# A change to a kernel

A Trainium2 kernel in Tile for eight cores. Each change is traced through the code before it is run; then its result is given, and at the end why.

## The inputs

From the reference program:

~~~python
D_MODEL = 2048
BATCH = 1
SEQ = 1024
DEPTH = 1
ATT_HEADS = 16
ATT_KV_HEADS = 2
ATT_HEAD_DIM = 64
ATT_GROUP = ATT_HEADS // ATT_KV_HEADS
ATT_WIDTH = ATT_HEADS * ATT_HEAD_DIM
ATT_KV_WIDTH = ATT_KV_HEADS * ATT_HEAD_DIM
WINDOW = 128
BLOCK = 128
ROPE_THETA = 10000.0
GLA_HEADS = 4
GLA_WIDTH = D_MODEL // 2
GLA_KEY_WIDTH = GLA_WIDTH // 2
GLA_DK = GLA_KEY_WIDTH // GLA_HEADS
GLA_DV = GLA_WIDTH // GLA_HEADS
GLA_RANK = 16
GLA_NORMALIZER = 16.0
GLA_CHUNK = 16
MIX_WIDTH = ATT_WIDTH + GLA_WIDTH
SPLIT_SIZES = (ATT_WIDTH, ATT_KV_WIDTH, ATT_KV_WIDTH, ATT_WIDTH,
               GLA_KEY_WIDTH, GLA_KEY_WIDTH, GLA_WIDTH, GLA_WIDTH, GLA_RANK)
IN_WIDTH = sum(SPLIT_SIZES)
DN_ALPHA = (2.0 * DEPTH) ** 0.25
DN_BETA = (8.0 * DEPTH) ** -0.25
LN_EPS = 1e-5
RMS_EPS = 1e-5
kernel_name = "hymba_swa_sink_gla_deepnorm"
_first_inputs = setup_float32
_narrow_inputs = setup_float32
~~~

The reference program's inputs, by name, type and shape, before any split over the cores:

~~~text
x: bfloat16 [1, 1024, 2048]
w_in: bfloat16 [1, 2048, 5392]
w_gk_up: bfloat16 [1, 16, 512]
b_gk: bfloat16 [1, 512]
attn_sinks: bfloat16 [1, 16]
gla_norm_w: bfloat16 [1, 256]
w_out: bfloat16 [1, 2048, 2048]
ln_g: bfloat16 [1, 2048]
ln_b: bfloat16 [1, 2048]
~~~

## The kernel

This version passes the check below.

~~~python
import numpy as np
import ml_dtypes
import concourse.bass as bass
import concourse.tile as tile
from concourse import mybir
from concourse.libnrt import (
    PhysicalAddress,
    get_dma_mask_from_physical,
    logical_to_physical_core_id,
)
BF = mybir.dt.bfloat16
F32 = mybir.dt.float32
AF = mybir.ActivationFunctionType
ALU = mybir.AluOpType
AX = mybir.AxisListType
ALPHA = 2.0 ** 0.25
LN_EPS = 1e-5
RMS_EPS = 1e-5
NEG = -30000.0
CLAMP = 1e34
NB = 4
KT = 16
SUB = 32
def input_shard_spec():
    g = ("core_b", "hbm")
    return {
        "w_gk_up": (None, None, g),
        "b_gk": (None, g),
        "attn_sinks": (None, g),
        "w_out": (None, None, g),
        "ln_g": (None, g),
        "ln_b": (None, g),
    }
def _constants():
    p = np.arange(128)
    cols = []
    cols.append(np.eye(128))
    q, j = p[:, None], p[None, :]
    prev = np.where(j > q, 0.0, NEG)
    cur = np.where(j <= q, 0.0, NEG)
    cols.append(np.concatenate([prev, cur], 1))
    t, i = p[:, None], p[None, :]
    w = -1.0 / 16.0
    ref = (np.arange(128) // SUB) * SUB + SUB // 2 - 1
    c_a = w * ((t <= i).astype(float) - (t <= ref[None, :]))
    c_c = w * (t <= i)
    c_e = np.full((128, 2), w)
    cols += [c_a, c_c, c_e]
    for s in range(128 // SUB):
        r = s * SUB + SUB // 2 - 1
        cols.append(w * ((t <= r).astype(float) - (t <= i)))
    cols.append(w * (t > i))
    cols.append((t <= i).astype(float))
    packed = np.concatenate(cols, 1).astype(np.float32)
    half = 32
    inv = 1.0 / (10000.0 ** (np.arange(half, dtype=np.float32) * 2.0 / 64))
    ang = np.arange(1024, dtype=np.float32)[:, None] * inv[None, :].astype(np.float32)
    sc = 8.0 ** -0.5
    c, s = np.cos(ang) * sc, np.sin(ang) * sc
    rope = np.concatenate([c, c, -s, s], 1)
    same = np.concatenate([np.ones((1024, 64)), np.zeros((1024, 64))], 1)
    rope = np.concatenate([rope, same], 0)
    per_half = np.zeros((2, 128, 257), np.float32)
    per_half[0, :, 0:128] = NEG
    per_half[0, :, 128:256] = cur
    per_half[1, :, 0:256] = np.concatenate([prev, cur], 1)
    per_half[1, :, 256] = 1.0
    bf = ml_dtypes.bfloat16
    return packed.astype(bf), rope.astype(bf), per_half.reshape(256, 257).astype(bf)
O_ID, O_MASK, O_C1, O_C2, O_CL, O_TRI = 0, 128, 384, 642, 1154, 1282
CW = 1410
def _bc(ap, dim, n):
    shape = list(ap.shape)
    shape[dim] = n
    return ap.broadcast_to(shape)
def _send(tc, cc, sem, sends_of, per):
    for arm in tc.SwitchCoreId([mybir.EngineType.Pool], n=256):
        logical = arm.logical
        r = logical % 8
        node = arm.node_id_4 & 1
        sends = sends_of(r)
        targets = [logical_to_physical_core_id(logical - r + t, node, trn_type="TRN2") for _, _, t in sends]
        masks = [get_dma_mask_from_physical(arm.pa.phys, t) for t in targets]
        taken, transfers = 0, [None] * len(targets)
        for n in sorted(range(len(targets)), key=lambda n: bin(masks[n]).count("1")):
            free = [e for e in range(16) if (masks[n] & ~taken) >> e & 1][:per]
            assert len(free) == per
            use = sum(1 << e for e in free)
            taken |= use
            pa = PhysicalAddress.from_phys(targets[n])
            transfers[n] = bass.RemoteDMATransfer(
                dma_engine_mask=use,
                srcs=[sends[n][0]],
                dsts=[bass.Dst(sends[n][1], rid=pa.rid, pnc=pa.pnc, write_sem=sem.sem)],
            )
        cc.remote_dma_fused(transfers)
def kernel(tc, ins, outs):
    nc = tc.nc
    x, w_in, out = ins["x"], ins["w_in"], outs[0]
    packed, rope, per_half = _constants()
    d_const = nc.inline_tensor(packed, name="k_const")
    d_rope = nc.inline_tensor(rope, name="k_rope")
    d_half = nc.inline_tensor(per_half, name="k_half")
    pid = nc.partition_id()
    hf = pid // 4
    g = pid % 4
    kvh = g // 2
    odd = pid % 2
    with (
        tc.sbuf_pool(name="persist", bufs=1) as P,
        tc.sbuf_pool(name="work", bufs=2) as W,
        tc.psum_pool(name="ps", bufs=3) as PS,
    ):
        def bank(tag, shape, dt=F32):
            return PS.tile(shape, dt, name=tag, tag=tag, bufs={"mm": 2, "gl": 3, "at": 3}[tag])
        CH = [(0, 2), (2, 4), (4, 6), (6, 8), (8, 10), (10, 12), (12, 14), (14, 16)]
        chunk_of = {k: (c, k - lo) for c, (lo, hi) in enumerate(CH) for k in range(lo, hi)}
        xT = [P.tile([128, hi - lo, 512], BF, name=f"xT{lo}") for lo, hi in CH]
        w1a = [P.tile([128, hi - lo, 272], BF, name=f"w1a{lo}") for lo, hi in CH]
        w1v = [P.tile([128, hi - lo, 256], BF, name=f"w1v{lo}") for lo, hi in CH]
        w2a = [P.tile([128, 8, 320], BF, name=f"w2a{c}") for c in range(2)]
        w2b = [P.tile([128, 8, 512], BF, name=f"w2b{c}") for c in range(2)]
        wo = [P.tile([128, 8, 512], BF, name=f"wo{c}") for c in range(2)]
        cst = P.tile([128, CW], BF, name="cst")
        rp = P.tile([128, 2, NB, 128], BF, name="rp")
        hfc = P.tile([128, 257], BF, name="hfc")
        wup = P.tile([17, 128], BF, name="wup")
        sinks = P.tile([128, 4], BF, name="sinks")
        gw = P.tile([128, 2], BF, name="gw")
        lng = P.tile([128, 512], BF, name="lng")
        lnb = P.tile([128, 512], BF, name="lnb")
        xr = P.tile([128, NB, 512], BF, name="xr")
        def xs(k, t):
            c, kk = chunk_of[k]
            return xT[c][:, kk, t * 128:(t + 1) * 128]
        warm = P.tile([128, 512], BF, name="warm")
        nc.vector.memset(warm[:], 0.0)
        wk = w_in[0].rearrange("(k p) e -> p k e", p=128)
        C_Q, C_K, C_V, C_Z = 0, 1024, 1152, 1280
        C_GQ, C_GK, C_GV, C_GZ, C_LR = 2304, 2816, 3328, 4352, 5376
        wqk = w_in[0][:, C_GQ:C_GV].rearrange("(k p) (a e) -> p k a e", p=128, a=2)
        for c, (lo, hi) in enumerate(CH):
            ks = slice(lo, hi)
            nc.sync.dma_start_transpose(out=xT[c][:], in_=x[0, bass.ds(hf * 512, 512), lo * 128:hi * 128])
            nc.sync.dma_start(out=w1v[c][:], in_=wk[:, ks, bass.ds(C_GV + g * 256, 256)])
            for a in range(2):
                nc.scalar.dma_start(out=w1a[c][:, :, a * 128:a * 128 + 128], in_=wqk[:, ks, a, bass.ds(g * 128, 128)])
            nc.gpsimd.dma_start(out=w1a[c][:, :, 256:272], in_=wk[:, ks, C_LR:C_LR + 16])
        nc.sync.dma_start(out=cst[:], in_=d_const[:, :])
        nc.gpsimd.dma_start(out=wup[0:16, :], in_=ins["w_gk_up"][0])
        nc.gpsimd.dma_start(out=wup[16:17, :], in_=ins["b_gk"][:, :])
        for c in range(2):
            ks = slice(8 * c, 8 * c + 8)
            nc.sync.dma_start(out=w2a[c][:, :, 0:256], in_=wk[:, ks, bass.ds(C_Q + g * 256, 256)])
            nc.sync.dma_start(out=w2a[c][:, :, 256:320], in_=wk[:, ks, bass.ds(C_K + odd * 128 + kvh * 64, 64)])
        nc.sync.dma_start(out=rp[:, 0], in_=d_rope[bass.ds(hf * 512, 512), :].rearrange("(t p) c -> p t c", p=128))
        nc.sync.dma_start(out=rp[:, 1], in_=d_rope[bass.ds(odd * 1024 + hf * 512, 512), :].rearrange("(t p) c -> p t c", p=128))
        nc.sync.dma_start(out=hfc[:], in_=d_half[bass.ds(hf * 128, 128), :])
        for c in range(2):
            ks = slice(8 * c, 8 * c + 8)
            nc.sync.dma_start(out=w2b[c][:, :, 0:256], in_=wk[:, ks, bass.ds(C_Z + g * 256, 256)])
            nc.sync.dma_start(out=w2b[c][:, :, 256:512], in_=wk[:, ks, bass.ds(C_GZ + g * 256, 256)])
        nc.gpsimd.dma_start(out=sinks[:], in_=ins["attn_sinks"][0:1, :].partition_broadcast(128))
        nc.gpsimd.dma_start(out=gw[:], in_=ins["gla_norm_w"][0].rearrange("(c p) -> p c", p=128), allow_slow_non_contiguous=True)
        wok = ins["w_out"][0].rearrange("(k p) e -> p k e", p=128)
        for c in range(2):
            nc.sync.dma_start(out=wo[c][:], in_=wok[:, 8 * c:8 * c + 8, :])
        nc.sync.dma_start(out=xr[:], in_=x[0, bass.ds(hf * 512, 512), bass.ds(g * 512, 512)].rearrange("(t p) c -> p t c", p=128))
        nc.sync.dma_start(out=lng[:], in_=ins["ln_g"][0:1, :].partition_broadcast(128))
        nc.sync.dma_start(out=lnb[:], in_=ins["ln_b"][0:1, :].partition_broadcast(128))
        ident = cst[:, O_ID:O_ID + 128]
        gw8 = P.tile([128, 2], F32, name="gw8")
        nc.vector.tensor_scalar(out=gw8[:], in0=gw[:], scalar1=8.0, scalar2=None, op0=ALU.mult)
        nsink = P.tile([128, 4], F32, name="nsink")
        nc.vector.tensor_scalar(out=nsink[:], in0=sinks[:], scalar1=-1.0, scalar2=None, op0=ALU.mult)
        mhalf = P.tile([128, 1], F32, name="mhalf")
        nc.gpsimd.memset(mhalf[:], -0.5)
        leps = P.tile([128, 1], F32, name="leps")
        nc.gpsimd.memset(leps[:], LN_EPS)
        hfs = P.tile([128, 1], F32, name="hfs")
        nc.vector.tensor_copy(out=hfs[:], in_=hfc[:, 256:257])
        kql = [P.tile([128, 272], BF, name=f"kql{t}") for t in range(NB)]
        vg = [P.tile([128, 256], BF, name=f"vg{t}") for t in range(NB)]
        kqT = [P.tile([128, 2, 128], BF, name=f"kqT{t}") for t in range(NB)]
        lrT = P.tile([17, 512], BF, name="lrT")
        nc.gpsimd.memset(lrT[:], 1.0)
        sp = P.tile([128, NB, 128], BF, name="sp")
        qt = [P.tile([128, 2, 128], BF, name=f"qt{t}") for t in range(NB)]
        AT = [P.tile([128, 128], BF, name=f"AT{t}") for t in range(NB)]
        L = [None] + [P.tile([128, 256], F32, name=f"L{t}") for t in range(1, NB + 1)]
        Pc = [None] + [P.tile([128, 1], F32, name=f"Pc{t}") for t in range(1, NB)]
        for t in range(NB):
            nc.gpsimd.memset(AT[t][:], 0.0)
        soft = P.tile([128, 1], F32, name="soft")
        nc.scalar.activation(out=soft[:], in_=warm[:, 0:1], func=AF.Softplus)
        kT = P.tile([128, 5, 128], BF, name="kT")
        kvx = P.tile([128, NB, 64], BF, name="kvx")
        qT = [P.tile([128, 2, 128], BF, name=f"qT{t}") for t in range(NB)]
        st = [dict() for _ in range(NB)]
        rS = P.tile([128, 256], F32, name="rS")
        yall = [P.tile([128, 4, 4, 128], BF, name=f"yall{t}") for t in range(NB)]
        sall = [P.tile([128, 4, 6], F32, name=f"sall{t}") for t in range(NB)]
        oall = [P.tile([128, 8, 512], BF, name=f"oall{t}") for t in range(NB)]
        Sb = [P.tile([128, 256], BF, name=f"Sb{t}") for t in range(NB)]
        kvr = P.tile([128, 2, 5, 64], BF, name="kvr")
        shared = [rS, kvr] + yall + sall + oall
        def phase1():
            tags = ["gl"] * 3 + ["at"] * 3 + ["mm"] * 2
            banks = [bank(tag, [128, 272 if n % 2 == 0 else 256]) for n, tag in enumerate(tags)]
            acc, accv = banks[0::2], banks[1::2]
            for _ in range(9):
                nc.tensor.matmul(acc[0][:, 0:256], lhsT=warm[:, 0:128], rhs=warm[:, 0:256], start=True, stop=True)
            for k in range(KT):
                c, kk = chunk_of[k]
                for t in (3, 0, 1, 2):
                    nc.tensor.matmul(accv[t][:], lhsT=xs(k, t), rhs=w1v[c][:, kk, :], start=k == 0, stop=k == KT - 1)
                    nc.tensor.matmul(acc[t][:], lhsT=xs(k, t), rhs=w1a[c][:, kk, :], start=k == 0, stop=k == KT - 1)
            for t in (3, 0, 1, 2):
                nc.vector.tensor_copy(out=kql[t][:], in_=acc[t][:])
                nc.scalar.copy(out=vg[t][:], in_=accv[t][:])
        def gla_t(t):
            tp = bank("gl", [128, 3, 128], BF)
            nc.tensor.transpose(tp[0:16, 2, :], kql[t][:, 256:272], ident)
            nc.tensor.transpose(tp[:, 0, :], kql[t][:, 0:128], ident)
            nc.tensor.transpose(tp[:, 1, :], kql[t][:, 128:256], ident)
            nc.vector.tensor_copy(out=lrT[0:16, t * 128:(t + 1) * 128], in_=tp[0:16, 2, :])
            nc.scalar.copy(out=kqT[t][:], in_=tp[:, 0:2, :])
        def gla_gate():
            gk = bank("gl", [128, NB, 128])
            for t in range(NB):
                nc.tensor.matmul(gk[:, t, :], lhsT=lrT[:, t * 128:(t + 1) * 128], rhs=wup[:], start=True, stop=True)
            nc.scalar.activation(out=sp[:], in_=gk[:], func=AF.Softplus, scale=-1.0)
        def gla_e(t):
            e1, e2 = bank("gl", [128, 386]), bank("gl", [128, 4, 128])
            nc.tensor.matmul(e1[:, 0:258], lhsT=sp[:, t, :], rhs=cst[:, O_C1:O_C1 + 258], start=True, stop=True)
            nc.tensor.matmul(e1[:, 258:386], lhsT=cst[:, O_CL:O_CL + 128], rhs=sp[:, t, :], start=True, stop=True)
            nc.tensor.matmul(e2[:], lhsT=sp[:, t, :], rhs=cst[:, O_C2:O_C2 + 512], start=True, stop=True)
            x1 = W.tile([128, 386], F32, name="x1")
            x2 = W.tile([128, 4, 128], F32, name="x2", tag="th")
            nc.scalar.activation(out=x1[:], in_=e1[:], func=AF.Exp)
            nc.scalar.activation(out=x2[:], in_=e2[:], func=AF.Exp)
            kt = W.tile([128, 4, 128], BF, name="kt")
            kd = W.tile([128, 128], BF, name="kd")
            nc.vector.tensor_tensor(out=kd[:], in0=x1[:, 258:386], in1=kql[t][:, 128:256], op=ALU.mult)
            nc.vector.scalar_tensor_tensor(out=qt[t][:], in0=x1[:, 0:256].rearrange("p (a b) -> p a b", a=2), scalar=CLAMP, in1=_bc(kqT[t][:, 0:1, :], 1, 2), op0=ALU.min, op1=ALU.mult)
            nc.vector.scalar_tensor_tensor(out=kt[:], in0=x2[:], scalar=CLAMP, in1=_bc(kqT[t][:, 1:2, :], 1, 4), op0=ALU.min, op1=ALU.mult)
            st[t].update(x1=x1, kt=kt, kd=kd)
        def gla_s(t):
            x1, kt, kd = st[t]["x1"], st[t]["kt"], st[t]["kd"]
            ad = bank("gl", [128, 384])
            nc.tensor.matmul(ad[:, 128:384], lhsT=kd[:], rhs=vg[t][:], start=True, stop=True)
            for s in range(128 // SUB):
                nc.tensor.matmul(ad[:, s * SUB:(s + 1) * SUB], lhsT=kt[:, s, :], rhs=qt[t][:, 0, s * SUB:(s + 1) * SUB], start=True, stop=True)
            if t == 0:
                nc.vector.tensor_copy(out=L[1][:], in_=ad[:, 128:384])
                nc.vector.tensor_copy(out=Pc[1][:], in_=x1[:, 256:257])
            else:
                nc.vector.scalar_tensor_tensor(out=L[t + 1][:], in0=L[t][:], scalar=x1[:, 256:257], in1=ad[:, 128:384], op0=ALU.mult, op1=ALU.add)
                if t + 1 < NB:
                    nc.vector.tensor_tensor(out=Pc[t + 1][:], in0=Pc[t][:], in1=x1[:, 256:257], op=ALU.mult)
            nc.vector.copy_predicated(out=AT[t][:], mask=cst[:, O_TRI:O_TRI + 128].bitcast(mybir.dt.uint16), data=ad[:, 0:128])
        def rope(out, src, tab, n):
            src = src.rearrange("p (h d) -> p h d", d=64)
            A = W.tile([128, n, 64], BF, name="ropeA", tag=f"ropeA{n}")
            B = W.tile([128, n, 64], BF, name="ropeB", tag=f"ropeB{n}")
            nc.vector.tensor_tensor(out=A[:], in0=src, in1=_bc(tab[:, :, 0:64], 1, n), op=ALU.mult)
            nc.vector.tensor_tensor(out=B[:, :, 0:32], in0=src[:, :, 32:64], in1=_bc(tab[:, :, 64:96], 1, n), op=ALU.mult)
            nc.vector.tensor_tensor(out=B[:, :, 32:64], in0=src[:, :, 0:32], in1=_bc(tab[:, :, 96:128], 1, n), op=ALU.mult)
            nc.vector.tensor_tensor(out=out, in0=A[:], in1=B[:], op=ALU.add)
        def in_a(t):
            pa = bank("mm", [128, 320])
            for k in range(KT):
                nc.tensor.matmul(pa[:], lhsT=xs(k, t), rhs=w2a[k // 8][:, k % 8, :], start=k == 0, stop=k == KT - 1)
                if k < KT - 1:
                    yield
            pc = W.tile([128, 320], BF, name="pc")
            nc.scalar.copy(out=pc[:], in_=pa[:])
            rope(kvx[:, t:t + 1, :], pc[:, 256:320], rp[:, 1, t:t + 1, :], 1)
            qr = W.tile([128, 4, 64], BF, name="qr", bufs=4)
            rope(qr[:], pc[:, 0:256], rp[:, 0, t:t + 1, :], 4)
            st[t]["qr"] = qr
            yield
        def in_b(t):
            pb = bank("mm", [128, 512])
            for k in range(KT):
                nc.tensor.matmul(pb[:], lhsT=xs(k, t), rhs=w2b[k // 8][:, k % 8, :], start=k == 0, stop=k == KT - 1)
                if k < KT - 1:
                    yield
            th = W.tile([128, 512], F32, name="th", tag="th")
            nc.scalar.activation(out=th[:], in_=pb[:], func=AF.Tanh, scale=0.5)
            sz = W.tile([128, 512], BF, name="sz", bufs=4)
            nc.vector.scalar_tensor_tensor(out=sz[:], in0=th[:], scalar=1.0, in1=pb[:], op0=ALU.add, op1=ALU.mult)
            st[t]["sz"] = sz
            yield
        def project(t):
            pz = bank("mm", [128, 512])
            n = 0
            for c in range(4):
                for s in range(4):
                    kt_ = 2 * s + c if c < 2 else 8 + 2 * s + c - 2
                    nc.tensor.matmul(pz[:], lhsT=yall[t][:, s, c, :], rhs=wo[kt_ // 8][:, kt_ % 8, :], start=n == 0, stop=n == 15)
                    n += 1
                    if n < 16:
                        yield
            z = W.tile([128, 512], F32, name="z")
            nc.vector.scalar_tensor_tensor(out=z[:], in0=xr[:, t, :], scalar=ALPHA, in1=pz[:], op0=ALU.mult, op1=ALU.add)
            bs = W.tile([128, 6], F32, name="bs")
            nc.vector.bn_stats(out=bs[:], in_=z[:])
            st[t].update(z=z, bs=bs)
            yield
        def stream():
            for t in (3, 0, 1, 2):
                yield from in_a(t)
            for t in range(NB):
                yield from in_b(t)
            for t in range(NB):
                yield from project(t)
        filler = stream()
        def fill(n):
            for _ in range(n):
                next(filler)
        def ready(t, name):
            while name not in st[t]:
                next(filler)
        def q_t(t):
            qr = st[t]["qr"]
            tp = bank("at", [128, 2, 128], BF)
            for n in range(2):
                nc.tensor.transpose(tp[:, n, :], qr[:, 2 * n:2 * n + 2, :].rearrange("p a d -> p (a d)"), ident)
            nc.scalar.copy(out=qT[t][:], in_=tp[:])
        def keys():
            kd2 = W.tile([128, 5, 2, 64], BF, name="kd2", bufs=1)
            nc.vector.tensor_copy(out=kd2[:], in_=_bc(kvr[:, 0, :, :].unsqueeze(2), 2, 2))
            tp = bank("at", [128, 5, 128], BF)
            for t in range(5):
                nc.tensor.transpose(tp[:, t, :], kd2[:, t].rearrange("p a d -> p (a d)"), ident)
            nc.scalar.copy(out=kT[:], in_=tp[:])
        def att_s(t):
            mask = hfc[:, 0:256] if t == 0 else cst[:, O_MASK:O_MASK + 256]
            sc = [bank("at", [128, 2, 256]) for _ in range(2)]
            for pr in range(2):
                for o in range(2):
                    r = slice(64 * o, 64 * o + 64)
                    nc.tensor.matmul(sc[o][:, pr, :], lhsT=qT[t][r, pr, :], rhs=kT[r, t:t + 2, :], start=True, stop=True)
            nm = W.tile([128, 4], F32, name="nm")
            rsum = W.tile([128, 4], F32, name="rsum")
            ms = W.tile([128, 4, 256], F32, name="ms", bufs=1)
            pp = W.tile([128, 4, 256], BF, name="pp")
            ns = nsink[:].rearrange("p (pr o) -> p o pr", o=2)
            for o in range(2):
                for pr in range(2):
                    i = 2 * o + pr
                    nc.vector.tensor_tensor_reduce(out=ms[:, i, :], in0=sc[o][:, pr, :], in1=mask, scale=-1.0, scalar=ns[:, o, pr:pr + 1], op0=ALU.add, op1=ALU.min, accum_out=nm[:, i:i + 1])
                    nc.scalar.activation(out=pp[:, i, :], in_=ms[:, i, :], func=AF.Exp, scale=-1.0, bias=nm[:, i:i + 1], accum_out=rsum[:, i:i + 1])
            es = W.tile([128, 4], F32, name="es")
            nc.vector.tensor_tensor(out=es[:].rearrange("p (o pr) -> p o pr", o=2), in0=nm[:].rearrange("p (o pr) -> p o pr", o=2), in1=ns, op=ALU.subtract)
            nc.scalar.activation(out=es[:], in_=es[:], func=AF.Exp)
            den = W.tile([128, 4], F32, name="den")
            nc.vector.tensor_tensor(out=den[:], in0=rsum[:], in1=es[:], op=ALU.add)
            rden = W.tile([128, 4], F32, name="rden")
            nc.vector.reciprocal(out=rden[:], in_=den[:])
            st[t].update(pp=pp, rden=rden)
        def att_p(t):
            pp = st[t]["pp"]
            ptp = bank("gl", [128, 4, 2, 128], BF)
            for i in range(4):
                for c in range(2):
                    nc.tensor.transpose(ptp[:, i, c, :], pp[:, i, c * 128:(c + 1) * 128], ident)
            pt = W.tile([128, 4, 2, 128], BF, name="pt")
            nc.scalar.copy(out=pt[:, 0:2], in_=ptp[:, 0:2])
            nc.vector.tensor_copy(out=pt[:, 2:4], in_=ptp[:, 2:4])
            st[t]["pt"] = pt
        def att_g(t):
            og = bank("gl", [128, 256])
            nc.tensor.matmul(og[:], lhsT=AT[t][:], rhs=vg[t][:], start=True, stop=False)
            nc.tensor.matmul(og[:], lhsT=qt[t][:, 1, :], rhs=Sb[t][:], start=False, stop=True)
            junk = W.tile([128, 256], BF, name="junk")
            ss = W.tile([128, 1], F32, name="ss")
            nc.scalar.activation(out=junk[:], in_=og[:], func=AF.Square, accum_out=ss[:])
            rs = W.tile([128, 1], F32, name="rs")
            nc.vector.tensor_scalar(out=ss[:], in0=ss[:], scalar1=256.0 * 128.0 * RMS_EPS, scalar2=None, op0=ALU.add)
            nc.gpsimd.tensor_tensor(out=rs[:], in0=ss[:], in1=mhalf[:], op=ALU.pow)
            st[t].update(og=og, rs=rs)
        def att_v(t):
            ready(t, "sz")
            pt, rden, sz, og, rs = (st[t][n] for n in ("pt", "rden", "sz", "og", "rs"))
            po = bank("gl", [128, 4, 64])
            for i in range(4):
                for c in range(2):
                    nc.tensor.matmul(po[:, i, :], lhsT=pt[:, i, c, :], rhs=kvr[:, 1, t + c, :], start=c == 0, stop=c == 1)
            y = W.tile([128, 512], BF, name="y")
            nc.vector.scalar_tensor_tensor(out=y[:, 256:512], in0=og[:], scalar=rs[:], in1=sz[:, 256:512], op0=ALU.mult, op1=ALU.mult)
            oa = W.tile([128, 4, 64], BF, name="oa")
            nc.vector.tensor_tensor(out=oa[:], in0=po[:], in1=_bc(rden[:].unsqueeze(2), 2, 64), op=ALU.mult)
            nc.vector.tensor_tensor(out=y[:, 0:256].rearrange("p (pr o d) -> p o pr d", pr=2, o=2), in0=oa[:].rearrange("p (o pr) d -> p o pr d", o=2), in1=sz[:, 0:256].rearrange("p (pr o d) -> p o pr d", pr=2, o=2), op=ALU.mult)
            st[t]["y"] = y
        def att_y(t):
            y = st[t]["y"]
            yp = bank("gl", [128, 4, 128], BF)
            for n in (2, 3, 0, 1):
                nc.tensor.transpose(yp[:, n, :], y[:, n * 128:(n + 1) * 128], ident)
            yT = W.tile([128, 4, 128], BF, name="yT")
            for n in range(2):
                nc.vector.tensor_scalar(out=yT[:, 2 + n, :], in0=yp[:, 2 + n, :], scalar1=gw8[:, n:n + 1], scalar2=None, op0=ALU.mult)
            nc.scalar.mul(out=yT[:, 0:2, :], in_=yp[:, 0:2, :], mul=0.5)
            st[t]["yT"] = yT
        with (
            tc.collective(replica_groups=[list(range(8))], sems=2 + 3 * NB, shared_outs=[s[:] for s in shared]) as cc,
            tc.manual_schedule(engines={mybir.EngineType.PE}),
        ):
            s_state, s_kv = cc.sems[0:2]
            s_y, s_s, s_o = (cc.sems[2 + n * NB:2 + (n + 1) * NB] for n in range(3))
            def mine4(src, dst_of):
                return lambda r: [(src, dst_of(r % 4), r - r % 4 + n) for n in range(4)]
            def send_kv():
                def sends(r):
                    own, halo = kvr[:, r % 2, 1:5, :], kvr[:, r % 2, 0, :]
                    return [(kvx[:], own, r), (kvx[:], own, r ^ 1), (kvx[:, NB - 1, :], halo, r ^ 4), (kvx[:, NB - 1, :], halo, r ^ 5)]
                _send(tc, cc, s_kv, sends, 4)
                cc.wait_inc(s_kv, 16, acquire=[kvr[:]])
            def send_state():
                _send(tc, cc, s_state, lambda r: [(L[NB][:], rS[:], r ^ 4)], 8)
                cc.wait_inc(s_state, 8, acquire=[rS[:]])
            def state():
                Sin = P.tile([128, 256], F32, name="Sin")
                nc.vector.tensor_scalar(out=Sin[:], in0=rS[:], scalar1=hfs[:], scalar2=None, op0=ALU.mult)
                nc.vector.tensor_copy(out=Sb[0][:], in_=Sin[:])
                for t in range(1, NB):
                    nc.vector.scalar_tensor_tensor(out=Sb[t][:], in0=Sin[:], scalar=Pc[t][:], in1=L[t][:], op0=ALU.mult, op1=ALU.add)
            def send_y(t):
                _send(tc, cc, s_y[t], mine4(st[t]["yT"][:], lambda n: yall[t][:, n]), 4)
                cc.wait_inc(s_y[t], 16, acquire=[yall[t][:]])
            def send_s(t):
                _send(tc, cc, s_s[t], mine4(st[t]["bs"][:], lambda n: sall[t][:, n]), 4)
                cc.wait_inc(s_s[t], 16, acquire=[sall[t][:]])
            def norm(t):
                z = st[t]["z"]
                mv = W.tile([128, 2], F32, name="mv")
                nc.vector.bn_aggr(out=mv[:], in_=sall[t][:].rearrange("p a b -> p (a b)"))
                rstd = W.tile([128, 1], F32, name="rstd")
                ve = W.tile([128, 1], F32, name="ve")
                nc.scalar.activation(out=ve[:], in_=mv[:, 1:2], func=AF.Sqrt, bias=leps[:])
                nc.vector.reciprocal(out=rstd[:], in_=ve[:])
                zn = W.tile([128, 512], BF, name="zn")
                nc.vector.tensor_scalar(out=zn[:], in0=z[:], scalar1=mv[:, 0:1], scalar2=rstd[:], op0=ALU.subtract, op1=ALU.mult)
                nc.vector.tensor_tensor(out=zn[:], in0=zn[:], in1=lng[:], op=ALU.mult)
                o2 = W.tile([128, 512], BF, name="o2")
                nc.vector.tensor_tensor(out=o2[:], in0=zn[:], in1=lnb[:], op=ALU.add)
                st[t]["o2"] = o2
            def send_o(t):
                _send(tc, cc, s_o[t], lambda r: [(st[t]["o2"][:], oall[t][:, r], 0)], 8)
            def store(t):
                for arm in tc.SwitchCoreId([mybir.EngineType.Pool, mybir.EngineType.SP], n=256):
                    if arm.logical % 8 == 0:
                        cc.wait_inc(s_o[t], 64, acquire=[oall[t][:]])
                        for h in range(2):
                            nc.sync.dma_start(out=out[0, h * 512 + t * 128:h * 512 + (t + 1) * 128, :], in_=oall[t][:, 4 * h:4 * h + 4, :].rearrange("p s c -> p (s c)"))
            phase1()
            fill(16)
            for t in range(NB):
                gla_t(t)
            fill(8)
            gla_gate()
            fill(16)
            gla_e(0)
            fill(8)
            gla_e(1)
            fill(8)
            gla_s(0)
            gla_e(2)
            fill(8)
            send_kv()
            q_t(0)
            gla_s(1)
            gla_e(3)
            fill(4)
            gla_s(2)
            q_t(1)
            fill(4)
            gla_s(3)
            send_state()
            q_t(2)
            q_t(3)
            keys()
            fill(2)
            att_s(0)
            fill(8)
            att_s(1)
            state()
            att_p(0)
            fill(3)
            att_g(0)
            att_v(0)
            fill(8)
            att_y(0)
            send_y(0)
            att_s(2)
            att_p(1)
            att_g(1)
            fill(4)
            att_v(1)
            fill(8)
            att_y(1)
            send_y(1)
            att_s(3)
            att_p(2)
            att_g(2)
            fill(4)
            att_v(2)
            fill(8)
            att_y(2)
            send_y(2)
            att_p(3)
            att_g(3)
            fill(4)
            att_v(3)
            fill(8)
            att_y(3)
            send_y(3)
            ready(0, "bs")
            send_s(0)
            ready(1, "bs")
            norm(0)
            send_s(1)
            send_o(0)
            ready(2, "bs")
            send_s(2)
            norm(1)
            send_o(1)
            store(0)
            ready(3, "bs")
            norm(2)
            send_s(3)
            send_o(2)
            norm(3)
            send_o(3)
            store(1)
            store(2)
            store(3)
~~~

## The check

Each version is built for the chip and then run in the instruction-level simulator with its race detector on. The run must end, and the outputs must be finite and agree with the reference within bounds. A version can fail by a data race, a semaphore race, a deadlock, NaN or inf, wrong values, a read of memory that it has not written, or a refusal by the build. The simulator fills memory that was never written with NaN and refuses most reads of bytes that still belong to an earlier tile. Tile gives a tile its slot at its first write; tiles of one tag take their slots in the order in which the code first writes them, while other ready work may be reordered; a deadlock over slots is found when the kernel is built.

## Change 1, to the kernel above

~~~diff
--- before.py
+++ after.py
@@ -113,7 +113,7 @@
     ):
         def bank(tag, shape, dt=F32):
             return PS.tile(shape, dt, name=tag, tag=tag, bufs={"mm": 2, "gl": 3, "at": 3}[tag])
-        CH = [(0, 2), (2, 4), (4, 6), (6, 8), (8, 10), (10, 12), (12, 14), (14, 16)]
+        CH = [(0, 1), (1, 2), (2, 4), (4, 6), (6, 8), (8, 10), (10, 12), (12, 14), (14, 16)]
         chunk_of = {k: (c, k - lo) for c, (lo, hi) in enumerate(CH) for k in range(lo, hi)}
         xT = [P.tile([128, hi - lo, 512], BF, name=f"xT{lo}") for lo, hi in CH]
         w1a = [P.tile([128, hi - lo, 272], BF, name=f"w1a{lo}") for lo, hi in CH]
@@ -208,7 +208,7 @@
             tags = ["gl"] * 3 + ["at"] * 3 + ["mm"] * 2
             banks = [bank(tag, [128, 272 if n % 2 == 0 else 256]) for n, tag in enumerate(tags)]
             acc, accv = banks[0::2], banks[1::2]
-            for _ in range(9):
+            for _ in range(21):
                 nc.tensor.matmul(acc[0][:, 0:256], lhsT=warm[:, 0:128], rhs=warm[:, 0:256], start=True, stop=True)
             for k in range(KT):
                 c, kk = chunk_of[k]
@@ -230,6 +230,7 @@
             for t in range(NB):
                 nc.tensor.matmul(gk[:, t, :], lhsT=lrT[:, t * 128:(t + 1) * 128], rhs=wup[:], start=True, stop=True)
             nc.scalar.activation(out=sp[:], in_=gk[:], func=AF.Softplus, scale=-1.0)
+            nc.scalar.activation(out=soft[:], in_=warm[:, 0:1], func=AF.Exp)
         def gla_e(t):
             e1, e2 = bank("gl", [128, 386]), bank("gl", [128, 4, 128])
             nc.tensor.matmul(e1[:, 0:258], lhsT=sp[:, t, :], rhs=cst[:, O_C1:O_C1 + 258], start=True, stop=True)
@@ -259,26 +260,28 @@
                 if t + 1 < NB:
                     nc.vector.tensor_tensor(out=Pc[t + 1][:], in0=Pc[t][:], in1=x1[:, 256:257], op=ALU.mult)
             nc.vector.copy_predicated(out=AT[t][:], mask=cst[:, O_TRI:O_TRI + 128].bitcast(mybir.dt.uint16), data=ad[:, 0:128])
-        def rope(out, src, tab, n):
+        def rope(eng, out, src, tab, n):
             src = src.rearrange("p (h d) -> p h d", d=64)
             A = W.tile([128, n, 64], BF, name="ropeA", tag=f"ropeA{n}")
             B = W.tile([128, n, 64], BF, name="ropeB", tag=f"ropeB{n}")
-            nc.vector.tensor_tensor(out=A[:], in0=src, in1=_bc(tab[:, :, 0:64], 1, n), op=ALU.mult)
-            nc.vector.tensor_tensor(out=B[:, :, 0:32], in0=src[:, :, 32:64], in1=_bc(tab[:, :, 64:96], 1, n), op=ALU.mult)
-            nc.vector.tensor_tensor(out=B[:, :, 32:64], in0=src[:, :, 0:32], in1=_bc(tab[:, :, 96:128], 1, n), op=ALU.mult)
-            nc.vector.tensor_tensor(out=out, in0=A[:], in1=B[:], op=ALU.add)
+            eng.tensor_tensor(out=A[:], in0=src, in1=_bc(tab[:, :, 0:64], 1, n), op=ALU.mult)
+            eng.tensor_tensor(out=B[:, :, 0:32], in0=src[:, :, 32:64], in1=_bc(tab[:, :, 64:96], 1, n), op=ALU.mult)
+            eng.tensor_tensor(out=B[:, :, 32:64], in0=src[:, :, 0:32], in1=_bc(tab[:, :, 96:128], 1, n), op=ALU.mult)
+            eng.tensor_tensor(out=out, in0=A[:], in1=B[:], op=ALU.add)
+        def rope_q(t):
+            qr = W.tile([128, 4, 64], BF, name="qr", bufs=4)
+            rope(nc.gpsimd, qr[:], st[t]["pc"][:, 0:256], rp[:, 0, t:t + 1, :], 4)
+            st[t]["qr"] = qr
         def in_a(t):
             pa = bank("mm", [128, 320])
             for k in range(KT):
                 nc.tensor.matmul(pa[:], lhsT=xs(k, t), rhs=w2a[k // 8][:, k % 8, :], start=k == 0, stop=k == KT - 1)
                 if k < KT - 1:
                     yield
-            pc = W.tile([128, 320], BF, name="pc")
+            pc = W.tile([128, 320], BF, name="pc", bufs=4)
             nc.scalar.copy(out=pc[:], in_=pa[:])
-            rope(kvx[:, t:t + 1, :], pc[:, 256:320], rp[:, 1, t:t + 1, :], 1)
-            qr = W.tile([128, 4, 64], BF, name="qr", bufs=4)
-            rope(qr[:], pc[:, 0:256], rp[:, 0, t:t + 1, :], 4)
-            st[t]["qr"] = qr
+            rope(nc.vector, kvx[:, t:t + 1, :], pc[:, 256:320], rp[:, 1, t:t + 1, :], 1)
+            st[t]["pc"] = pc
             yield
         def in_b(t):
             pb = bank("mm", [128, 512])
@@ -329,11 +332,9 @@
                 nc.tensor.transpose(tp[:, n, :], qr[:, 2 * n:2 * n + 2, :].rearrange("p a d -> p (a d)"), ident)
             nc.scalar.copy(out=qT[t][:], in_=tp[:])
         def keys():
-            kd2 = W.tile([128, 5, 2, 64], BF, name="kd2", bufs=1)
-            nc.vector.tensor_copy(out=kd2[:], in_=_bc(kvr[:, 0, :, :].unsqueeze(2), 2, 2))
             tp = bank("at", [128, 5, 128], BF)
             for t in range(5):
-                nc.tensor.transpose(tp[:, t, :], kd2[:, t].rearrange("p a d -> p (a d)"), ident)
+                nc.tensor.transpose(tp[:, t, :], _bc(kvr[:, 0, t:t + 1, :], 1, 2), ident)
             nc.scalar.copy(out=kT[:], in_=tp[:])
         def att_s(t):
             mask = hfc[:, 0:256] if t == 0 else cst[:, O_MASK:O_MASK + 256]
@@ -406,7 +407,7 @@
             st[t]["yT"] = yT
         with (
             tc.collective(replica_groups=[list(range(8))], sems=2 + 3 * NB, shared_outs=[s[:] for s in shared]) as cc,
-            tc.manual_schedule(engines={mybir.EngineType.PE}),
+            tc.manual_schedule(engines={mybir.EngineType.PE, mybir.EngineType.Activation, mybir.EngineType.DVE, mybir.EngineType.Pool}),
         ):
             s_state, s_kv = cc.sems[0:2]
             s_y, s_s, s_o = (cc.sems[2 + n * NB:2 + (n + 1) * NB] for n in range(3))
@@ -422,11 +423,11 @@
                 _send(tc, cc, s_state, lambda r: [(L[NB][:], rS[:], r ^ 4)], 8)
                 cc.wait_inc(s_state, 8, acquire=[rS[:]])
             def state():
-                Sin = P.tile([128, 256], F32, name="Sin")
-                nc.vector.tensor_scalar(out=Sin[:], in0=rS[:], scalar1=hfs[:], scalar2=None, op0=ALU.mult)
-                nc.vector.tensor_copy(out=Sb[0][:], in_=Sin[:])
+                nc.gpsimd.tensor_scalar(out=Sb[0][:], in0=rS[:], scalar1=hfs[:], scalar2=None, op0=ALU.mult)
                 for t in range(1, NB):
-                    nc.vector.scalar_tensor_tensor(out=Sb[t][:], in0=Sin[:], scalar=Pc[t][:], in1=L[t][:], op0=ALU.mult, op1=ALU.add)
+                    Sc = W.tile([128, 256], F32, name="Sc")
+                    nc.gpsimd.tensor_scalar(out=Sc[:], in0=rS[:], scalar1=Pc[t][:], scalar2=hfs[:], op0=ALU.mult, op1=ALU.mult)
+                    nc.gpsimd.tensor_tensor(out=Sb[t][:], in0=Sc[:], in1=L[t][:], op=ALU.add)
             def send_y(t):
                 _send(tc, cc, s_y[t], mine4(st[t]["yT"][:], lambda n: yall[t][:, n]), 4)
                 cc.wait_inc(s_y[t], 16, acquire=[yall[t][:]])
@@ -456,84 +457,79 @@
                         for h in range(2):
                             nc.sync.dma_start(out=out[0, h * 512 + t * 128:h * 512 + (t + 1) * 128, :], in_=oall[t][:, 4 * h:4 * h + 4, :].rearrange("p s c -> p (s c)"))
             phase1()
-            fill(16)
+            fill(8)
             for t in range(NB):
                 gla_t(t)
-            fill(8)
+            fill(4)
             gla_gate()
-            fill(16)
+            fill(4)
+            rope_q(3)
             gla_e(0)
             fill(8)
             gla_e(1)
+            gla_s(0)
             fill(8)
-            gla_s(0)
+            rope_q(0)
             gla_e(2)
+            gla_s(1)
             fill(8)
-            send_kv()
-            q_t(0)
-            gla_s(1)
             gla_e(3)
-            fill(4)
             gla_s(2)
-            q_t(1)
-            fill(4)
+            fill(8)
+            rope_q(1)
             gla_s(3)
             send_state()
+            q_t(3)
+            q_t(0)
+            fill(16)
+            send_kv()
+            rope_q(2)
+            state()
+            q_t(1)
+            fill(10)
+            keys()
             q_t(2)
-            q_t(3)
-            keys()
-            fill(2)
             att_s(0)
-            fill(8)
+            fill(6)
             att_s(1)
-            state()
+            fill(4)
             att_p(0)
-            fill(3)
             att_g(0)
+            fill(6)
             att_v(0)
-            fill(8)
+            fill(6)
             att_y(0)
             send_y(0)
             att_s(2)
             att_p(1)
             att_g(1)
-            fill(4)
+            fill(6)
             att_v(1)
-            fill(8)
+            fill(6)
             att_y(1)
             send_y(1)
             att_s(3)
             att_p(2)
             att_g(2)
-            fill(4)
+            fill(6)
             att_v(2)
-            fill(8)
+            fill(6)
             att_y(2)
             send_y(2)
             att_p(3)
             att_g(3)
-            fill(4)
+            fill(6)
             att_v(3)
-            fill(8)
+            fill(6)
             att_y(3)
             send_y(3)
-            ready(0, "bs")
-            send_s(0)
-            ready(1, "bs")
-            norm(0)
-            send_s(1)
-            send_o(0)
-            ready(2, "bs")
-            send_s(2)
-            norm(1)
-            send_o(1)
-            store(0)
-            ready(3, "bs")
-            norm(2)
-            send_s(3)
-            send_o(2)
-            norm(3)
-            send_o(3)
-            store(1)
-            store(2)
-            store(3)
+            for t in range(NB):
+                ready(t, "bs")
+                send_s(t)
+                if t < NB - 1:
+                    fill(8)
+                norm(t)
+                send_o(t)
+                if t:
+                    store(t - 1)
+            store(NB - 1)
~~~

### Trace

1. Hunks in order.
 - `CH` has nine chunks: (0,1) and (1,2) replace (0,2). This touches `xT`, `w1a`, `w1v` and `chunk_of`.
 - The warm loop goes from 9 to 21 matmuls into `acc[0]`.
 - `gla_gate` gains an Exp activation into `soft`.
 - `rope` takes an engine. `rope_q(t)` runs on `nc.gpsimd`, and `pc` has bufs=4 and is kept in `st[t]`.
 - `keys` drops `kd2` and transposes a broadcast view of `kvr`.
 - `manual_schedule` now covers PE, Activation, DVE and Pool.
 - `state` drops `Sin`, moves to Pool and adds `Sc` in `W`.
 - The main sequence has new fill counts, `send_kv` after `send_state`, and a loop at the tail.

2. Chunks. k=0 maps to (0,0), k=1 to (1,0), k=2 to (2,0), k=15 to (8,1). The first transposing load has a [512, 128] source and a [128, 1, 512] destination. The free size 128 is not below one crossbar tile, all transposes stay on the one SP queue, and the names `xT0`, `xT1`, `xT2` differ. Total bytes are unchanged.

3. Warm loop. All 21 matmuls use start=True into `acc[0][:, 0:256]`. The k=0 matmul with `start=k == 0` later overwrites all 272 columns, so no warm value survives.

4. `soft` is written twice and read nowhere. `warm` was set by memset, so Exp gives 1. This is harmless.

5. Fill counts: does `st[t]["pc"]` exist before each `rope_q`? `in_a` yields 16 times, in the order 3,0,1,2.
 - 8+4+4=16, so `rope_q(3)` finds `pc`.
 - 8+8 brings 32, so `rope_q(0)` finds it. 8+8 brings 48, for `rope_q(1)`. fill(16) brings 64, then `send_kv` with all of `kvx` written, then `rope_q(2)`.
 - Each `q_t` comes after its `rope_q`. `pc` and `qr` have four slots each, so nothing is recycled early.

6. Later fills. 64+10=74, then 80, 84 and 90 at `att_v(0)`; sz[0] exists at 80. `att_v(1)` is at 102 (sz[1] at 96) and `att_v(2)` at 114 (sz[2] at 112). `att_v(3)` is at 126 and `ready(t, "sz")` draws two more. fill(6) then reaches 134, six matmuls into `project(0)`, which reads `yall[0]` after `send_y(0)`. The tail draws bs at 144, 160, 176 and 192. The last `if t < NB - 1` skips fill, so the generator is not exhausted.

7. Can fixed program order on four engines lock slots?
 - "gl" after phase 1: `og` is held from `att_g` to `att_v`, with `po` beside it, two of three. "at": `att_s` takes two of three. "mm": each tile is drained at its last yield, and phase 1 evacuates t=3 (the mm pair) first.
 - `x1`, `kt`, `kd` (two slots): e(0), e(1), s(0) frees one, e(2), s(1), e(3). `pp`: `att_s(2)` follows `att_p(0)`. `rden`: `att_s(2)` follows `att_v(0)`. `z`: `project(2)` finishes after `norm(0)`.
 Each release precedes the next claim in written order, so no cycle appears.

8. Can cores lock each other? Pool order is ropes 3, 0, 1, send and wait state, send and wait kv, rope 2, `state`. Every core sends before it waits, and `kvx` of a peer depends on PE work whose Pool ropes come earlier. At the tail, core 0 waits in `store(t-1)` after its own `send_s(t)` and `send_o(t)`; the peers' `send_o(t-1)` needs only `send_s(t-1)`. Counts are unchanged: 16, 8, 64. No lock found.

9. `state` on Pool. `Sb[t] = rS*Pc*hfs + L[t]` equals the old value. All operands are SBUF and both pointer scalars are F32. `rS` is read after the wait with `acquire=[rS[:]]`. Pool to Pool through `Sc` is each core's own partitions, and Tile orders it in any case.

10. Rope on Pool reads `pc`, `rp` and writes SBUF tiles; no PSUM operand appears, so the GpSimd ban is not touched.

11. `keys`: the view `_bc(kvr[:, 0, t:t + 1, :], 1, 2)` is [128,2,64] with a zero step, giving the same 128 columns as `kd2`. PE reads `kvr` after the acquire; `att_v` already does so. Whether the builder's transpose takes a three-dimensional zero-step operand is not shown; the Trainium skill does not say.

12. Space: do `Sc` (2 x 1024) and two more `pc` slots (2 x 640) fit, with `Sin` (1024) and `kd2` (1280) gone? Net growth is 1024 bytes per partition. Each tile is rounded to 32 bytes.
 - Weights and x: xT 16384, w1a 8704, w1v 8192, w2a 10240, w2b 16384, wo 16384 = 76288.
 - Constants: cst 2848, rp 2048, hfc 544, wup 256, sinks and gw 64, lng and lnb 2048, xr 4096, warm 1024, five small tiles 160 = 13088, running 89376.
 - GLA: kql 2176, vg 2048, kqT 2048, lrT 1024, sp 1024, qt 2048, AT 1024, L 4096, Pc 96, soft 32 = 15616, running 104992.
 - Rest: kT 1280, kvx 512, qT 2048, rS 1024, yall 16384, sall 384, oall 32768, Sb 2048, kvr 1280 = 57728. Persist is 162720.

13. `W`: x1 3136, th 4096, kt 2048, kd 512, rope tags 2560, pc 2560, qr 2048, sz 4096, z 4096, bs 64, five four-wide statistics 320, ms 4096, pp 4096, pt 4096, junk 1024, ss and rs 128, y 2048, oa 1024, yT 2048, mv, rstd and ve 192, zn 2048, o2 2048, Sc 2048. The sum is 50432.

14. Total 162720 + 50432 = 213152. The Trainium skill's SBUF page gives 224 KiB active less 16 KiB of descriptor scratch, about 208 KiB, which is 212992. The sum is slightly over. The kernel before the change totals 212128, several hundred bytes under, so it fits by the same count. Unrounded, the new total is about 212310 and would fit, so the result hangs on the 32-byte rounding of the small tiles and on the limit being exactly 208 KiB.

15. Weighing. Order, counts, slots and values all close. The padded byte total passes the limit, and that would be met at allocation, before any run. The zero-step transpose is a second, weaker build risk. The forecast is a refusal for space, with real uncertainty because the margin is small.

Verdict before the run: the build refuses it (chance of passing: 42 in 100).

### Result

The version was refused by the build.

~~~text
AssertionError: matmul: the stationary operand (lhsT) lowers to [[640, 128], [0, 2], [1, 64]], which must be a [K, M] pattern with exactly one free dimension (got 3 dims including the partition dim); slice or rearrange lhsT so its free dims merge (the compiler back end: "RHS AP can only have one free dimension")
~~~

## Trying a fix

The message concerns a stationary operand, here the input of the transpose in `keys`. In `kvr` a partition holds 2 * 5 * 64 = 640 elements, so [640, 128] is the partition dimension; `_bc` supplies [0, 2] and the head supplies [1, 64]. Steps 0 and 1 cannot merge into one free dimension. Step 11 left this open; dropping `kd2` set it off. The other transposes read contiguous columns. The repair supplies the doubled row in memory, so the copy returns. At two bytes an element it needs 1280 bytes, while step 14 already counts 213152 against about 208 KiB. It therefore takes a slot of tag `x1` (1544 bytes), and `Sc` takes tag `kt` (1024 bytes), both idle after `gla_s(3)`.

~~~diff
--- before.py
+++ after.py
@@ -333,7 +333,9 @@
             nc.scalar.copy(out=qT[t][:], in_=tp[:])
         def keys():
+            kd2 = W.tile([128, 5, 2, 64], BF, name="kd2", tag="x1")
+            nc.vector.tensor_copy(out=kd2[:], in_=_bc(kvr[:, 0, :, :].unsqueeze(2), 2, 2))
             tp = bank("at", [128, 5, 128], BF)
             for t in range(5):
-                nc.tensor.transpose(tp[:, t, :], _bc(kvr[:, 0, t:t + 1, :], 1, 2), ident)
+                nc.tensor.transpose(tp[:, t, :], kd2[:, t].rearrange("p a d -> p (a d)"), ident)
             nc.scalar.copy(out=kT[:], in_=tp[:])
         def att_s(t):
@@ -426,5 +428,5 @@
                 nc.gpsimd.tensor_scalar(out=Sb[0][:], in0=rS[:], scalar1=hfs[:], scalar2=None, op0=ALU.mult)
                 for t in range(1, NB):
-                    Sc = W.tile([128, 256], F32, name="Sc")
+                    Sc = W.tile([128, 256], F32, name="Sc", tag="kt")
                     nc.gpsimd.tensor_scalar(out=Sc[:], in0=rS[:], scalar1=Pc[t][:], scalar2=hfs[:], op0=ALU.mult, op1=ALU.mult)
                     nc.gpsimd.tensor_tensor(out=Sb[t][:], in0=Sc[:], in1=L[t][:], op=ALU.add)
~~~

The transposes again read 128 contiguous elements, as in the passing kernel. Sharing removes the 2048 bytes of `Sc` and adds none for `kd2`, so the count falls to 211104. Both tags have their last earlier readers in `gla_s(3)`, before `state` and `keys`, so the slots should free without a cycle. What remains is a fault hidden behind this refusal, in the Pool forms or in the fixed order of four engines; passing is more likely than not. Chance of passing: 70 in 100.

The patched version passed the check.

The run confirms that the doubled row in `kd2` closes the refusal, and that the shared slots build and pass; the patched version was not run on a chip. It cures the fault for the check and gives up the part of the change that removed the vector copy from `keys`. Moving `Sc` to tag `kt` was not tested alone, so the run does not show that the space had to be saved.

## Why change 1 failed

The deciding rule is the build's own, stated in the message: a stationary operand must be a `[K, M]` pattern with exactly one free dimension. No skill page is needed for it.

Before the change `kd2` protected these lines. For each of the five key blocks it held two copies of the 64 columns side by side in memory, so `rearrange("p a d -> p (a d)")` gave one run of 128 elements.

On a chip. The build refuses this version, so no program exists and nothing reaches a chip.

The trace in hindsight. The refusal was foreseen, but by a wrong cause: space. Step 11 named the very operand and left it open. Step 15 is false in ranking it "a second, weaker build risk": the reported refusal is that operand.

Step 8 is false in "send and wait state, send and wait kv": `cc.wait_inc` by default executes nothing and holds no engine; later uses of the acquired buffers wait.

Recounted, 162720 + 50432 = 213152 stands, slightly over about 208 KiB. The message does not settle whether the builder would have refused that too, and the patched version counts 211104, so its pass does not settle it either.

To carry over. When a copy that feeds a TensorE transpose is replaced by a broadcast view, write out the view's step and count pairs and check that the stationary operand's free dimensions merge into one; a zero-step repeat of a run of more than one element does not merge with that run.
